# A change to a kernel

A Trainium2 kernel in raw Bass. Each change is traced through the code before it is run; then its result is given, and at the end why.

## The inputs

From the reference program:

~~~python
D_MODEL = 1024
BATCH = 1
SEQ = 256
DEPTH = 2
CTX_LEN = 256
GRID_W = 64
D_MIX = D_MODEL
DIFF_HEADS = 4
DIFF_HEAD_DIM = 32
DIFF_V_DIM = 2 * DIFF_HEAD_DIM
DIFF_WIDTH = DIFF_HEADS * DIFF_V_DIM
HGRN_HEADS = 4
HGRN_K = 128
HGRN_V = 128
HGRN_WIDTH = HGRN_HEADS * HGRN_V
HGRN_CHUNK = 32
SWA_Q_HEADS = 4
SWA_KV_HEADS = 2
SWA_GROUP = SWA_Q_HEADS // SWA_KV_HEADS
SWA_HEAD_DIM = 64
SWA_WIDTH = SWA_Q_HEADS * SWA_HEAD_DIM
WINDOW = 128
Q_BLOCK = 128
D_FF = 2816
N_EXPERTS = 8
TOP_K = 2
ROPE_BASE = 10000.0
NORM_EPS = 1e-6
IN_SIZES = (DIFF_WIDTH,) * 3 + (HGRN_WIDTH,) * 5 + (SWA_WIDTH, SWA_KV_HEADS * SWA_HEAD_DIM, SWA_KV_HEADS * SWA_HEAD_DIM)
D_IN = sum(IN_SIZES)
N_DENSE = (DEPTH + 1) // 2
N_MOE = DEPTH // 2
F32 = jnp.float32
kernel_name = 'hymba_style_diffusion_hybrid_trunk'
_drawn_inputs = setup_inputs
def setup_inputs(seed: int = 0) -> dict:
    key = jax.random.key(seed)
    ks = jax.random.split(key, 24)
    nrm = lambda k, shape, s: jax.random.normal(k, shape, F32) * s
    gain = lambda k, shape: 1.0 + 0.02 * jax.random.normal(k, shape, F32)
    return {
        'x': nrm(ks[0], (BATCH, SEQ, D_MODEL), 1.0),
        'c': nrm(ks[1], (BATCH, D_MODEL), 1.0),
        'ctx': nrm(ks[2], (BATCH, CTX_LEN, D_MODEL), 1.0),
        'c_ctx': nrm(ks[3], (D_MODEL,), 1.0),
        'ada_w': nrm(ks[4], (DEPTH, D_MODEL, 6 * D_MODEL), 0.5 * D_MODEL ** -0.5),
        'ada_b': nrm(ks[5], (DEPTH, 6 * D_MODEL), 0.02),
        'norm_mix_g': gain(ks[6], (DEPTH, D_MODEL)),
        'norm_ffn_g': gain(ks[7], (DEPTH, D_MODEL)),
        'w_in': nrm(ks[8], (DEPTH, D_MODEL, D_IN), D_MODEL ** -0.5),
        'w_out': nrm(ks[9], (DEPTH, D_MIX, D_MODEL), D_MIX ** -0.5),
        'diff_qk_norm_g': gain(ks[10], (DEPTH, 2, DIFF_HEAD_DIM)),
        'diff_lambda': nrm(ks[11], (DEPTH, 4, DIFF_HEAD_DIM), 0.1),
        'diff_subln_g': gain(ks[12], (DEPTH, DIFF_V_DIM)),
        'hgrn_lb_logits': nrm(ks[13], (2, DEPTH, HGRN_WIDTH), 0.5),
        'hgrn_norm_g': gain(ks[14], (DEPTH, HGRN_V)),
        'swa_qk_norm_g': gain(ks[15], (DEPTH, 2, SWA_HEAD_DIM)),
        'swa_sink': nrm(ks[16], (DEPTH, SWA_Q_HEADS), 0.5),
        'ffn_w1': nrm(ks[17], (N_DENSE, D_MODEL, D_FF), D_MODEL ** -0.5),
        'ffn_w3': nrm(ks[18], (N_DENSE, D_MODEL, D_FF), D_MODEL ** -0.5),
        'ffn_w2': nrm(ks[19], (N_DENSE, D_FF, D_MODEL), D_FF ** -0.5),
        'moe_router': nrm(ks[20], (N_MOE, D_MODEL, N_EXPERTS), D_MODEL ** -0.5),
        'moe_w1': nrm(ks[21], (N_MOE, N_EXPERTS, D_MODEL, D_FF), D_MODEL ** -0.5),
        'moe_w3': nrm(ks[22], (N_MOE, N_EXPERTS, D_MODEL, D_FF), D_MODEL ** -0.5),
        'moe_w2': nrm(ks[23], (N_MOE, N_EXPERTS, D_FF, D_MODEL), D_FF ** -0.5),
    }
def setup_inputs(seed=0):
    import zlib
    import numpy as np
    out = dict(_drawn_inputs(seed))
    spreads = {}
    factors = {'norm_mix_g': 6.389,
     'norm_ffn_g': 3.872,
     'diff_qk_norm_g': 8.0,
     'diff_lambda': 2.712,
     'diff_subln_g': 50.52,
     'hgrn_lb_logits': 8.0,
     'hgrn_norm_g': 6.904,
     'swa_qk_norm_g': 8.0,
     'swa_sink': 8.0}
    for name, (base, spread) in spreads.items():
        noise = np.random.default_rng([zlib.crc32(name.encode()), seed]).standard_normal(out[name].shape)
        drawn = base * np.exp(spread * noise) if base else spread * noise
        out[name] = jnp.asarray(drawn.astype(out[name].dtype))
    for name, factor in factors.items():
        out[name] = (out[name] * factor).astype(out[name].dtype)
    return out
~~~

## The kernel

This version passes the check below. Parts that the changes do not touch are left out, as marked.

~~~python
from contextlib import ExitStack
import math
import numpy as np
import concourse.bass as bass
import concourse.mybir as mybir
F32 = mybir.dt.float32
U8 = mybir.dt.uint8
I32 = mybir.dt.int32
ALU = mybir.AluOpType
ACT = mybir.ActivationFunctionType
AX = mybir.AxisListType
P = 128
D = 1024
KC = D // P
NT = 4
CTX_TILES, LAT_TILES = (0, 1), (2, 3)
DEPTH = 2
# ... lines 18 to 24 left out
NH = 4
C_AQK, C_AV, C_BQ, C_BI, C_BFF, C_BFB, C_BG, C_C = 0, 512, 768, 1280, 1792, 2304, 2816, 3328
# ... lines 27 to 81 left out
def trunk(nc, t):
    ctx = ExitStack()
    with ctx:
# ... lines 85 to 87 left out
        def S(name):
            if name not in sems:
                sems[name] = ctx.enter_context(nc.semaphore(name))
            return sems[name]
        X = sb("X", [P, NT, D])
# ... lines 93 to 95 left out
        ARENA = sb("ARENA", [P, 161 * 256])
        MT = sb("MT", [P, 6, KC, 2])
        SC = sb("SC", [P, KC, 2])
        CIN = sb("CIN", [P, KC, 2])
        GMIX = sb("GMIX", [P, DEPTH, KC])
        GFFN = sb("GFFN", [P, DEPTH, KC])
        QKG = sb("QKG", [P, DEPTH, 2, 32])
        SUBG = sb("SUBG", [P, DEPTH, 64])
        HNG = sb("HNG", [P, DEPTH, 128])
        SQKG = sb("SQKG", [P, DEPTH, 2, 64])
        SINK = sb("SINK", [P, DEPTH, NH])
        NSINK = sb("NSINK", [P, DEPTH, NH])
        LBL = sb("LBL", [P, 2, DEPTH, NH])
        LBT = sb("LBT", [P, 6, 2, NH])
        LAM = sb("LAM", [P, DEPTH, 6])
# ... lines 111 to 114 left out
        def B(i):
            return PS[:, i, :]
        def kc(name, w=None):
            return K[:, K_AT[name]:K_AT[name] + (w or K_WIDTH[name])]
        ident = kc(K_ID)
        def A(at, *shape):
            n = int(np.prod(shape))
            a = int(at * 256)
            v = ARENA[:, a:a + n]
            names = "abcde"[:len(shape)]
            if len(shape) == 1:
                return v
            return v.rearrange(f"p ({' '.join(names)}) -> p {' '.join(names)}", **dict(zip(names[1:], shape[1:])))
        HT = A(0, KC, 512)
        ST = [A(0, NH, 512), A(8, NH, 512)]
        Q = A(16, NH, 512)
        QP = [A(24, NH, 512), A(32, NH, 512)]
        KE = [A(40, NH, 512), A(48, NH, 512)]
        FG = [A(56, NH, 512), A(64, NH, 512)]
        TB = [A(108, 1024), A(112, 1024)]
        SST = A(56, 3, 2, NH, P)
        KDT = A(68, 2, NH, P)
        V = A(72, NT, 512)
        G = A(80, NT, 512)
        AQK = A(88, NT, 512)
        AV = A(96, NT, 256)
        CQKV = A(100, NT, 512)
        MIX = A(108, NT, D)
        XN = A(24, NT, D)
        TMP = A(108, NT, 512)
        TMP2 = A(116, NT, 512)
# ... lines 146 to 156 stand in the diff
        ADAB = A(0, 512)
        MROW = A(2, 2, 512)
        ACTT = A(16, FC, 512)
        FTMP = A(61, 8, 512)
        in_layer0 = {
            "adab_loaded": 16, "ada_mm": 12, "ada_row": 12, "ada_spread": 12, "ada_cp": 12,
            "proj_mm": 8 * NT, "proj_act": 4 * NT, "proj_dve": 4 * NT,
            "qk_sq": 2, "qk_ss": 2, "qk_ms": 2, "qk_rstd": 2, "qk_x": 1 + NT, "qk_gained": 4, "qk_turned": 12,
            "qk_rotated": 4,
            "s_kt": 6, "s_kd": 6, "s_kv": 6, "s_st": 6 * NH, "s_o": NT, "t_tp": 7,
            "a_msk": 2 * 2 * NH, "o_tp": KC, "o_mt_act": KC // 2, "o_mt_dve": KC // 2, "o_gated": 2 * NT,
            "o_added": 2 * NT, "out_mm": 2 * NT}
# ... lines 169 to 171 left out
        for step in ("s", "mx", "nb", "exp", "r", "ratio", "p", "pt", "at", "pv", "o"):
            in_layer0["a_" + step] = 2 * NH * NT
        def since(L, name):
            return L * in_layer0[name]
        plan, index = [], {}
        def item(key, pieces, release):
            index[key] = len(plan)
            plan.append((pieces, release))
        def cols(w, a, n):
            return w.rearrange("(k p) n -> p k n", p=P)[:, :, a:a + n]
        def proj_units(L):
# ... lines 183 to 191 stand in the diff
            return out
        for L in range(DEPTH):
            for j in range(12):
                item(("ada", L, j), [(slice(0, 512), cols(t["ada_w"][L], 512 * j, 512))], ("ada_mm", since(L, "ada_mm") + j + 1))
            units = proj_units(L)
            for key in dict.fromkeys(u[0] for u in units):
                c0, w = next((u[3], u[4]) for u in units if u[0] == key)
                last = max(i for i, u in enumerate(units) if u[0] == key)
                if key == "c":
                    pieces = [(slice(64 * n, 64 * n + 64), cols(t["w_in"][L], C_C + 64 * h, 64))
                              for n, h in enumerate((0, 2, 1, 3))]
                    pieces.append((slice(256, 512), cols(t["w_in"][L], C_C + 256, 256)))
                else:
                    pieces = [(slice(0, w), cols(t["w_in"][L], c0, w))]
                item((key, L), pieces, ("proj_mm", since(L, "proj_mm") + last + 1))
            n_out = NT if L == 0 else 2
# ... lines 208 to 221 left out
        def slot_full(eng, key):
            n = index[key]
            eng.wait_ge(S(f"ring_full{n % 2}"), full[n])
# ... lines 225 to 227 left out
        def stage_end(eng, me):
            eng.drain().then_inc(S(f"{me}_stage_done"), 1)
            stage_count[me] += 1
            for other in ENG:
                if other != me:
                    eng.wait_ge(S(f"{other}_stage_done"), stage_count[me])
        def rng(L):
            return (0, 1) if L < DEPTH - 1 else (1,)
        def tiles(L):
            return range(NT) if L < DEPTH - 1 else LAT_TILES
        block = ctx.enter_context(nc.Block())
        def pe_ada(pe, L):
            for j in range(13):
# ... lines 241 to 252 left out
                if j >= 1:
# ... lines 254 to 261 left out
                    else:
                        for c in range(4):
                            mm = pe.matmul(B(4)[:, 2 * c:2 * c + 2], MROW[0:2, i % 2, P * c:P * c + P],
                                           ident[0:2, 0:2], start=True, stop=True)
                    mm.then_inc(S("ada_spread"), 1)
        def act_ada(act, L):
# ... lines 268 to 286 left out
        def norm_tiles(L, which):
            return list(range(NT)) if which == 0 else list(tiles(L))
        def act_norm(act, L, which):
            n, tt, v = "norm_", norm_tiles(L, which), 2 * L + which
            for x in tt:
                act.activation(A(0, D), X[:, x, :], ACT.Square,
                               accum_out=STAT[:, 0, x:x + 1]).then_inc(S(n + "ss"), 1)
                act.wait_ge(S(n + "ss"), 4 * v + tt.index(x) + 1)
            for k in range(1, KC, 2):
                act.wait_ge(S(n + "tp"), KC * v + k + 1)
                for r in sorted({x // 2 for x in tt}):
                    act.activation(HT[:, k, 256 * r:256 * r + 256], B(k % 4)[:, 256 * r:256 * r + 256], ACT.Identity,
                                   bias=MT[:, 3 * which, k, r:r + 1],
                                   scale=MT[:, 3 * which + 1, k, r:r + 1]).then_inc(S(n + "ht_act"), 1)
        def pool_norm(pool, L, which):
            n, tt, v = "norm_", norm_tiles(L, which), 2 * L + which
            a, b = tt[0], tt[-1] + 1
            pool.wait_ge(S(n + "ss"), 4 * v + len(tt))
            pool.tensor_scalar(STAT[:, 1, a:b], STAT[:, 0, a:b], 1.0 / D, EPS, ALU.mult, ALU.add).then_inc(S(n + "ms"), 1)
            pool.wait_ge(S(n + "ms"), v + 1)
            pool.tensor_tensor(STAT[:, 2, a:b], STAT[:, 1, a:b], NEGH[:, 0:b - a], ALU.pow).then_inc(S(n + "rstd"), 1)
# ... lines 308 to 318 left out
        def pe_norm(pe, L, which):
            n, tt, v = "norm_", norm_tiles(L, which), 2 * L + which
            nr = len({x // 2 for x in tt})
            pe.wait_ge(S(n + "xn"), 4 * v + len(tt))
            for k in range(KC):
                if k >= 4:
                    pe.wait_ge(S(n + ("ht_act" if k % 2 else "ht_dve")), 8 * v + nr * ((k - 4) // 2 + 1))
                for x in tt:
                    mm = pe.transpose(B(k % 4)[:, P * x:P * x + P], XN[:, x, P * k:P * k + P], ident)
                mm.then_inc(S(n + "tp"), 1)
        def proj_places(L):
            seen = {"act": 0, "dve": 0}
            for key, u, kind, c0, w, eng in proj_units(L):
                i = seen[eng]
                seen[eng] += 1
                yield key, u, kind, w, eng, (0 if eng == "act" else 4) + i % 4, i
        def pe_proj(pe, L):
            last = None
            for key, u, kind, w, eng, bank, i in proj_places(L):
                if key != last:
                    slot = slot_full(pe, (key, L))
                    last = key
                if i >= 4:
                    pe.wait_ge(S(f"proj_{eng}"), since(L, f"proj_{eng}") + i - 3)
                for k in range(KC):
                    if kind == "T":
                        mm = pe.matmul(B(bank), slot[:, k, P * u:P * u + P], HT[:, k, :], start=k == 0, stop=k == KC - 1)
                    else:
                        mm = pe.matmul(B(bank)[:, 0:w], HT[:, k, P * u:P * u + P], slot[:, k, 0:w],
                                       start=k == 0, stop=k == KC - 1)
                mm.then_inc(S("proj_mm"), 1)
        def act_proj(act, L):
            for n, (key, u, kind, w, eng, bank, i) in enumerate(proj_places(L)):
                if eng != "act":
                    continue
                act.wait_ge(S("proj_mm"), since(L, "proj_mm") + n + 1)
                if key == "bq":
                    act.activation(Q[:, u, :], B(bank), ACT.Silu).then_inc(S("proj_act"), 1)
                elif key == "bg":
                    act.activation(G[:, u, :], B(bank), ACT.Silu).then_inc(S("proj_act"), 1)
                else:
# ... lines 360 to 369 stand in the diff
        def dve_qk(dve, L):
            n = "qk_"
            c3 = CQKV[:, :, 0:384]
            a3 = AQK.rearrange("p a (g d) -> p (a g) d", d=32)
            dve.tensor_tensor(TMP, AQK, AQK, ALU.mult).then_inc(S(n + "sq"), 1)
            dve.tensor_tensor(TMP2[:, :, 0:384], c3, c3, ALU.mult).then_inc(S(n + "sq"), 1)
            dve.wait_ge(S(n + "sq"), since(L, n + "sq") + 2)
            dve.tensor_reduce(STAT[:, 0, 0:64], TMP.rearrange("p a (g d) -> p (a g) d", d=32), AX.X, ALU.add).then_inc(S(n + "ss"), 1)
            dve.tensor_reduce(STAT[:, 0, 64:88].rearrange("p (a g) -> p a g", g=6),
                              TMP2[:, :, 0:384].rearrange("p a (g d) -> p a g d", d=64), AX.X, ALU.add).then_inc(S(n + "ss"), 1)
            dve.wait_ge(S(n + "rstd"), since(L, n + "rstd") + 2)
            dve.tensor_tensor(a3, a3, bc(STAT[:, 2, 0:64], 2, 32), ALU.mult).then_inc(S(n + "x"), 1)
            for x in range(NT):
                v = CQKV[:, x, 0:384].rearrange("p (g d) -> p g d", d=64)
                dve.tensor_tensor(v, v, bc(STAT[:, 2, 64 + 6 * x:70 + 6 * x], 2, 64), ALU.mult).then_inc(S(n + "x"), 1)
            dve.wait_ge(S(n + "x"), since(L, n + "x") + 1 + NT)
            for j in range(2):
                v = AQK[:, :, 256 * j:256 * j + 256].rearrange("p a (g d) -> p a g d", d=32)
                g = bc(bc(QKG[:, L, j, :], 1, 8), 1, NT)
                dve.tensor_tensor(v, v, g, ALU.mult).then_inc(S(n + "gained"), 1)
            for j, (a, b) in enumerate(((0, 256), (256, 384))):
                v = CQKV[:, :, a:b].rearrange("p a (g d) -> p a g d", d=64)
                g = bc(bc(SQKG[:, L, j, :], 1, (b - a) // 64), 1, NT)
                dve.tensor_tensor(v, v, g, ALU.mult).then_inc(S(n + "gained"), 1)
        def pool_qk(pool, L):
            n = "qk_"
            pool.wait_ge(S(n + "ss"), since(L, n + "ss") + 2)
            pool.tensor_scalar(STAT[:, 1, 0:64], STAT[:, 0, 0:64], 1.0 / 32, EPS, ALU.mult, ALU.add).then_inc(S(n + "ms"), 1)
            pool.tensor_scalar(STAT[:, 1, 64:88], STAT[:, 0, 64:88], 1.0 / 64, EPS, ALU.mult, ALU.add).then_inc(S(n + "ms"), 1)
            pool.wait_ge(S(n + "ms"), since(L, n + "ms") + 2)
            pool.tensor_tensor(STAT[:, 2, 0:64], STAT[:, 1, 0:64], NEGH[:, :], ALU.pow).then_inc(S(n + "rstd"), 1)
            pool.tensor_tensor(STAT[:, 2, 64:88], STAT[:, 1, 64:88], NEGH[:, 0:24], ALU.pow).then_inc(S(n + "rstd"), 1)
            pool.wait_ge(S(n + "gained"), since(L, n + "gained") + 4)
            for x in LAT_TILES:
                for src, dim, g, kcos, ksin in ((AQK[:, x, :], 32, 16, K_C32, K_S32),
                                                (CQKV[:, x, 0:384], 64, 6, K_C64, K_S64)):
                    c = kc(kcos)[:, dim * (x - 2):dim * (x - 1)]
                    s = kc(ksin)[:, dim * (x - 2):dim * (x - 1)]
                    nf = dim // 4
                    w = g * dim
                    v = src.rearrange("p (g d) -> p g d", d=dim)
                    turned = TMP2[:, x, 0:w].rearrange("p (g h b f) -> p g h b f", h=2, b=2, f=nf)
                    halves = src.rearrange("p (g h b f) -> p g h b f", h=2, b=2, f=nf)
                    sh = s.rearrange("p (h b f) -> p h b f", h=2, b=2)
                    for b in range(2):
                        pool.tensor_tensor(turned[:, :, :, b, :], halves[:, :, :, 1 - b, :],
                                           bc(sh[:, :, b, :], 1, g), ALU.mult).then_inc(S(n + "turned"), 1)
                    pool.tensor_tensor(TMP[:, x, 0:w].rearrange("p (g d) -> p g d", d=dim), v, bc(c, 1, g),
                                       ALU.mult).then_inc(S(n + "turned"), 1)
                    k = 3 * (2 * (x - 2) + (0 if dim == 32 else 1) + 1)
                    pool.wait_ge(S(n + "turned"), since(L, n + "turned") + k)
                    pool.tensor_tensor(src, TMP[:, x, 0:w], TMP2[:, x, 0:w], ALU.add).then_inc(S(n + "rotated"), 1)
# ... lines 422 to 427 stand in the diff
                                      ALU.mult, ALU.add).then_inc(S(n + "f"), 1)
                    eng.tensor_scalar(KE[d][:, h, :], KE[d][:, h, :], LBT[:, 5, d, h:h + 1], None,
                                      ALU.mult).then_inc(S(n + "f"), 1)
                eng.wait_ge(S(n + "f"), since(L, n + "f") + 2 * NH)
            eng.tensor_tensor(QP[d], Q, FG[d], ALU.mult).then_inc(S(n + "qp"), 1)
            eng.wait_ge(S(n + "qp"), since(L, n + "qp") + 1)
        def hgrn_double(eng, L, d, n_level):
            n = f"h{d}_"
            m = LEVELS[n_level]
            nb = NH * 512 // m
# ... lines 438 to 441 left out
            early, late = (0, 1) if d == 0 else (1, 0)
            qv = QP[d].rearrange("p a b -> p (a b)").rearrange("p (b h m) -> p b h m", h=2, m=m)
            kv = KE[d].rearrange("p a b -> p (a b)").rearrange("p (b h m) -> p b h m", h=2, m=m)
            eng.wait_ge(S(n + "mm"), since(L, n + "mm") + n_level + 2)
            eng.tensor_tensor(qv[:, :, late, :], qv[:, :, late, :], bc(tv[:, :, early], 2, m), ALU.mult).then_inc(S(n + "upd"), 1)
            eng.tensor_tensor(kv[:, :, early, :], kv[:, :, early, :], bc(tv[:, :, late], 2, m), ALU.mult).then_inc(S(n + "upd"), 1)
            eng.tensor_tensor(new, tv[:, :, 0], tv[:, :, 1], ALU.mult).then_inc(S(n + "upd"), 1)
# ... lines 449 to 454 stand in the diff
                    pe.wait_ge(S(n + "qp"), since(L, n + "qp") + 1)
                    if n_level >= 1:
                        pe.wait_ge(S(n + "upd"), since(L, n + "upd") + 3 * n_level)
                    if n_level >= 0:
                        pe.wait_ge(S(n + "taken"), since(L, n + "taken") + n_level + 1)
                    for h in range(NH):
                        for x in ts:
                            c = slice(P * x, P * x + P)
                            q = Q if n_level < 0 else QP[d]
                            mm = pe.matmul(B(4 * d + h)[:, c], KE[d][:, h, c], q[:, h, c], start=True, stop=True)
                    mm.then_inc(S(n + "mm"), 1)
        def dve_take(dve, L, d, n_level):
            n = f"h{d}_"
            ts = list(tiles(L))
            a, nt = P * ts[0], len(ts)
            dve.wait_ge(S(n + "mm"), since(L, n + "mm") + n_level + 2)
            if n_level < 0:
                for h in range(NH):
                    src = B(4 * d + h)[:, a:].rearrange("p (x t) -> p x t", t=P)
                    dst = ST[d][:, h, a:].rearrange("p (x t) -> p x t", t=P)
                    ins = dve.tensor_tensor(dst, src, bc(ident, 1, nt), ALU.mult)
            else:
                for h in range(NH):
                    src = B(4 * d + h)[:, a:].rearrange("p (x t) -> p x t", t=P)
                    dst = ST[d][:, h, a:].rearrange("p (x t) -> p x t", t=P)
                    dve.wait_ge(S(n + "taken"), since(L, n + "taken") + n_level + 1)
# ... lines 481 to 487 stand in the diff
                dve_take(dve, L, 0, n_level)
                hgrn_double(dve, L, 0, n_level)
                dve_take(dve, L, 1, n_level)
        def pool_levels(pool, L):
# ... lines 492 to 497 stand in the diff
            for i in range(3):
                b0 = 4 * (i % 2)
                for d in range(2):
                    x = ORDER[d][i]
                    for h in range(NH):
                        mm = pe.transpose(B(b0 + d)[:, P * h:P * h + P], KE[d][:, h, P * x:P * x + P], ident)
                    mm.then_inc(S(n + "kt"), 1)
                for d in range(2):
                    x = ORDER[d][i]
                    pe.wait_ge(S(n + "kd"), since(L, n + "kd") + 2 * i + d + 1)
                    if i >= 2:
                        pe.wait_ge(S(n + "st"), since(L, n + "st") + 2 * NH * (i - 1))
                    for h in range(NH):
# ... lines 511 to 513 left out
            pe.wait_ge(S(n + "st"), since(L, n + "st") + 6 * NH)
            for j, x in enumerate(tiles(L)):
                c = slice(P * x, P * x + P)
                for h in range(NH):
# ... lines 518 to 527 left out
        def act_states(act, L):
# ... lines 529 to 536 left out
        def dve_states(dve, L):
            n = "s_"
            for i in range(3):
                for d in range(2):
                    x = ORDER[d][i]
                    dve.wait_ge(S(n + "kv"), since(L, n + "kv") + 2 * i + d + 1)
                    if i:
                        dve.wait_ge(S(n + "st"), since(L, n + "st") + 2 * NH * i)
                    for h in range(NH):
# ... lines 546 to 548 left out
                        else:
                            total = TB[d][:, NT * h + x:NT * h + x + 1]
# ... lines 551 to 555 left out
        def out_rows(L):
            ts = list(tiles(L))
            return slice(ts[0], ts[-1] + 1), len(ts)
        def dve_post(dve, L, name, c0, dim, gain, extra):
# ... lines 560 to 564 left out
            sq = OT[:, rows, 0:w]
# ... lines 566 to 590 left out
        def units(L):
            return [(kind, h, x) for x in tiles(L) for h in range(NH) for kind in "DW"]
        def keys(x):
# ... lines 594 to 596 left out
        def pe_qkt(pe, L):
            n = "t_"
            for b in range(7):
                for x in range(NT):
                    src = AQK[:, x, P * b:P * b + P] if b < 4 else CQKV[:, x, P * (b - 4):P * (b - 3)]
                    mm = pe.transpose(B(b)[:, P * x:P * x + P], src, ident)
                mm.then_inc(S(n + "tp"), 1)
        def act_qkt(act, L):
            for b in range(0, 7, 2):
                act.wait_ge(S("t_tp"), since(L, "t_tp") + b + 1)
                act.activation(QKT[:, b, :] if b < 4 else CT[:, b - 4, :], B(b), ACT.Copy)
        def dve_qkt(dve, L):
            for b in range(1, 7, 2):
                dve.wait_ge(S("t_tp"), since(L, "t_tp") + b + 1)
# ... lines 611 to 617 stand in the diff
                        pe.wait_ge(S(n + "exp"), since(L, n + "exp") + s - 1)
                    c, nk = slice(P * x, P * x + P), keys(x)
                    if kind == "D":
                        for m in range(2):
                            g = 2 * h + m
                            r = slice(32 * (g % 4), 32 * (g % 4) + 32)
                            mm = pe.matmul(B(2 * (s % 2) + m)[:, 0:nk], QKT[r, g // 4, c], QKT[r, 2 + g // 4, 0:nk],
                                           start=True, stop=True)
                    else:
# ... lines 627 to 642 stand in the diff
                        pe.wait_ge(S(n + "o"), since(L, n + "o") + u - 1)
                    nk = keys(x) // P
                    for k in range(nk):
                        v = AV[:, k, 64 * h:64 * h + 64] if kind == "D" else CQKV[:, k, 384 + 64 * (h // 2):448 + 64 * (h // 2)]
                        mm = pe.matmul(B(6 + u % 2)[:, 0:64], AT[:, u % 2, P * k:P * k + P], v, start=k == 0, stop=k == nk - 1)
# ... lines 648 to 673 stand in the diff
                        act.wait_ge(S(n + "pv"), since(L, n + "pv") + u - 1)
# ... lines 675 to 681 stand in the diff
                    dve.wait_ge(S(n + "s"), since(L, n + "s") + s + 1)
                    if kind == "D":
                        dve.tensor_reduce(AST[:, 0, s, :], PS[:, 2 * (s % 2):2 * (s % 2) + 2, 0:nk], AX.X,
                                          ALU.max).then_inc(S(n + "mx"), 1)
                        dve.wait_ge(S(n + "mx"), since(L, n + "mx") + s + 1)
                        dve.tensor_scalar(AST[:, 1, s, :], AST[:, 0, s, :], -(32 ** -0.5), None,
                                          ALU.mult).then_inc(S(n + "nb"), 1)
                    else:
                        src = B(2 * (s % 2))[:, 0:nk]
                        if x in LAT_TILES:
                            w = masked(L, s)
                            if w >= 2:
                                before = [i for i, (k, _, y) in enumerate(us) if k == "W" and y in LAT_TILES][w - 2]
                                dve.wait_ge(S(n + "exp"), since(L, n + "exp") + before + 1)
                            dst = MSK[:, w % 2, :]
                            o = 384 if x == 2 else 256
                            dve.tensor_tensor(dst[:, o:o + P], src[:, o:o + P], kc(K_SWA)[:, P * (x - 2):P * (x - 1)],
                                              ALU.add).then_inc(S(n + "msk"), 1)
                            if x == 2:
                                dve.tensor_copy(dst[:, 0:384], src[:, 0:384]).then_inc(S(n + "msk"), 1)
                            else:
                                dve.tensor_copy(dst[:, 0:256], src[:, 0:256])
                                dve.tensor_copy(dst[:, 384:512], src[:, 384:512]).then_inc(S(n + "msk"), 1)
                            dve.wait_ge(S(n + "msk"), since(L, n + "msk") + 2 * (w + 1))
                            src = dst
                        dve.tensor_reduce(AST[:, 0, s, 0:1], src, AX.X, ALU.max).then_inc(S(n + "mx"), 1)
                        dve.wait_ge(S(n + "mx"), since(L, n + "mx") + s + 1)
                        dve.tensor_scalar(AST[:, 1, s, 0:1], AST[:, 0, s, 0:1], -(64 ** -0.5), NSINK[:, L, h:h + 1],
                                          ALU.mult, ALU.min).then_inc(S(n + "nb"), 1)
                if 1 <= s <= len(us):
                    u = s - 1
                    kind, h, x = us[u]
                    nk = keys(x)
                    dve.wait_ge(S(n + "exp"), since(L, n + "exp") + u + 1)
                    if kind == "D":
                        dve.reciprocal(AST[:, 4, u, :], AST[:, 2, u, :]).then_inc(S(n + "r"), 1)
                        dve.wait_ge(S(n + "r"), since(L, n + "r") + u + 1)
# ... lines 719 to 726 stand in the diff
                        dve.wait_ge(S(n + "ratio"), since(L, n + "ratio") + u + 1)
# ... lines 728 to 735 stand in the diff
                    dve.tensor_scalar(MIX[:, x, c:c + 64], B(6 + u % 2)[:, 0:64], AST[:, 4, u, 0:1], None,
                                      ALU.mult).then_inc(S(n + "o"), 1)
        def pe_out(pe, L):
            n, ts = "o_", list(tiles(L))
            for k in range(KC):
                if k >= 4:
                    pe.wait_ge(S(n + ("mt_act" if k % 2 else "mt_dve")), since(L, n + ("mt_act" if k % 2 else "mt_dve")) + (k - 4) // 2 + 1)
                for x in ts:
                    mm = pe.transpose(B(k % 4)[:, P * x:P * x + P], MIX[:, x, P * k:P * k + P], ident)
# ... lines 745 to 747 left out
            for h in range(2):
                slot = slot_full(pe, ("out", L, h))
                for j, x in enumerate(ts):
                    i = len(ts) * h + j
# ... lines 752 to 754 left out
        def act_out(act, L):
            n, ts = "o_", list(tiles(L))
            for k in range(1, KC, 2):
                act.wait_ge(S(n + "tp"), since(L, n + "tp") + k + 1)
                act.activation(HT[:, k, P * ts[0]:], B(k % 4)[:, P * ts[0]:], ACT.Copy).then_inc(S(n + "mt_act"), 1)
        def dve_out(dve, L):
            n, ts = "o_", list(tiles(L))
            for k in range(0, KC, 2):
                dve.wait_ge(S(n + "tp"), since(L, n + "tp") + k + 1)
                dve.tensor_copy(HT[:, k, P * ts[0]:], B(k % 4)[:, P * ts[0]:]).then_inc(S(n + "mt_dve"), 1)
            for h in range(2):
                for j, x in enumerate(ts):
                    i = len(ts) * h + j
# ... lines 768 to 774 left out
        def pe_ffn(pe):
            for n, (f0, w) in enumerate(FT):
                for key, b0, sem, ev in (("w1", 0, "ffn_u_mm", "ffn_u"), ("w3", 4, "ffn_v_mm", "ffn_act")):
                    slot = slot_full(pe, (key, n))
# ... lines 779 to 785 left out
            for n in range(6):
                slot = slot_full(pe, ("w2", n)).rearrange("p k n -> p (k n)")
                for c in range(4 * n, min(4 * n + 4, FC)):
                    for x in range(NT):
# ... lines 790 to 842 left out
        def dve_route(dve):
            step = [0]
            def then(ins):
                step[0] += 1
                ins.then_inc(S("r_step"), 1)
# ... lines 848 to 882 left out
        def act_route(act):
            act.wait_ge(S("r_sel"), 1)
            act.activation(RV[:, 5, :], RV[:, 4, :], ACT.Exp).then_inc(S("r_exp"), 1)
# ... lines 886 to 888 left out
        def rounds(eng, body):
            n = eng.value_load(NROUND[0:1, 0:1], min_val=1, max_val=2)
            with eng.Fori(0, n) as c:
                with eng.Fori(0, N_EXP) as e:
                    body(c * N_EXP + e, e, c)
        def sp_moe(sp):
            for other in ENG:
                sp.wait_ge(S(f"{other}_stage_done"), MOE_STAGE)
# ... lines 897 to 907 left out
        def pe_moe(pe):
# ... lines 909 to 911 left out
            def body(i, e, c):
# ... lines 913 to 935 left out
                for g in range(6 + 1):
                    if g < 6:
# ... lines 938 to 942 left out
                        for f in range(4 * g, min(4 * g + 4, FC)):
                            mm = pe.transpose(B(TBK[g])[:, P * (f % 4):P * (f % 4) + P], UA[:, P * f:P * f + P], ident)
# ... lines 945 to 956 left out
                for x in range(2):
                    mm = pe.transpose(B(4)[:, P * x:P * x + P], PG[:, x, :], ident)
# ... lines 959 to 967 left out
        def act_moe(act):
            def body(i, e, c):
                for k in range(4, KC):
# ... lines 971 to 973 left out
                    act.activation(HE[:, k, :], B(6 + k // 4)[:, P * (k % 4):P * (k % 4) + P], ACT.Identity,
                                   bias=MT[:, 3, k, 1:2], scale=MT[:, 4, k, 1:2]).then_inc(S("m_he_act"), 1)
# ... lines 976 to 1040 left out
        for L in range(DEPTH):
# ... lines 1042 to 1046 left out
        def dve_setup(dve):
            step = [0]
            def then(ins):
                step[0] += 1
                ins.then_inc(S("setup_step"), 1)
# ... lines 1052 to 1060 left out
            for L in range(DEPTH):
# ... lines 1062 to 1073 left out
            for L in range(DEPTH):
                lam_init = 0.8 - 0.6 * math.exp(-0.3 * L)
                then(dve.tensor_tensor(LAM[:, L, 4:5], LAM[:, L, 3:4], LAM[:, L, 2:3], ALU.subtract))
                then(dve.tensor_scalar(LAM[:, L, 5:6], LAM[:, L, 4:5], -lam_init, None, ALU.add))
        def act_setup(act):
            act.wait_ge(S("small_loaded"), 16 * len(SMALL))
            act.activation(SC[:, :, :], CIN[:, :, :], ACT.Silu)
            act.wait_ge(S("lb_ready"), 1)
            act.wait_ge(S("lam_ready"), 1)
# ... lines 1083 to 1090 stand in the diff
                sp.dma_start(dst, src, allow_slow_non_contiguous=True).then_inc(S("small_loaded"), 16)
            for n, (pieces, _) in enumerate(plan):
                key = next(k for k, v in index.items() if v == n)
                if key[0] == "ada" and key[2] == 0:
                    L = key[1]
                    for other in ENG:
                        sp.wait_ge(S(f"{other}_stage_done"), ADA_STAGE(L))
                    sp.dma_start(ADAB[0:12, :], t["ada_b"][L].rearrange("(a n) -> a n", n=512)).then_inc(
# ... lines 1099 to 1101 left out
                for where, src in pieces:
                    if where is None:
                        rows = min(4, FC - 4 * src)
                        dst = RING[n % 2].rearrange("p k n -> p (k n)")[:, 0:rows * D].rearrange("p (c n) -> p c n", n=D)
                        w = t["ffn_w2"][0][4 * P * src:4 * P * src + rows * P, :].rearrange("(c p) n -> p c n", p=P)
                    else:
                        dst, w = RING[n % 2][:, :, where], src
                    sp.dma_start(dst, w).then_inc(S(f"ring_full{n % 2}"), 16)
            sp_moe(sp)
            sp.wait_ge(S("x_done"), 1)
            sp.dma_start(t["out"][0].rearrange("(a p) n -> p a n", p=P), X[:, 2:4, :]).then_inc(S("stored"), 16)
            sp.wait_ge(S("stored"), 16)
        @block.tensor
# ... lines 1115 to 1121 stand in the diff
                    stage_end(pe, "pe")
                pe_norm(pe, L, 1)
                if L == 0:
                    pe.wait_ge(S("norm_ht_act"), 16)
                    pe.wait_ge(S("norm_ht_dve"), 16)
                    pe_ffn(pe)
                else:
                    pe.wait_ge(S("norm_ht_act"), 28)
                    pe.wait_ge(S("norm_ht_dve"), 28)
                    pe_route(pe)
                stage_end(pe, "pe")
            pe_moe(pe)
        @block.scalar
        def _(act):
# ... lines 1136 to 1142 stand in the diff
                    stage_end(act, "act")
                act_norm(act, L, 1)
                if L == 0:
                    act_ffn(act)
                else:
                    act_route(act)
                stage_end(act, "act")
            act_moe(act)
        @block.gpsimd
# ... lines 1152 to 1158 stand in the diff
                    stage_end(pool, "pool")
                pool_norm(pool, L, 1)
                stage_end(pool, "pool")
        @block.vector
        def _(dve):
            dve_setup(dve)
            stage_end(dve, "dve")
            for L in range(DEPTH):
                lam_init = 0.8 - 0.6 * math.exp(-0.3 * L)
                dve_ada(dve, L)
# ... lines 1169 to 1178 stand in the diff
                stage_end(dve, "dve")
                dve_qkt(dve, L)
                dve_post(dve, L, "hp", 256, 128, HNG[:, L, :], None)
                stage_end(dve, "dve")
                dve_att(dve, L)
                stage_end(dve, "dve")
                dve_post(dve, L, "dp", 0, 64, SUBG[:, L, :], 1.0 - lam_init)
                stage_end(dve, "dve")
                dve_out(dve, L)
                stage_end(dve, "dve")
# ... lines 1189 to 1193 left out
                stage_end(dve, "dve")
# ... lines 1195 to 1214 left out
~~~

## The check

Each version is built for the chip and then run in the instruction-level simulator with its race detector on. The run must end, and the outputs must be finite and agree with the reference within bounds. A version can fail by a data race, a semaphore race, a deadlock, NaN or inf, wrong values, a read of memory that it has not written, or a refusal by the build. The simulator fills memory that was never written with NaN and refuses most reads of bytes that still belong to an earlier tile.

## Change 1, to the kernel above

~~~diff
--- before.py
+++ after.py
@@ -146,11 +146,11 @@
         RING = [A(129, KC, 512), A(145, KC, 512)]
         QKT = A(0, 4, 512)
         CT = A(8, 3, 512)
-        EX = A(24, 2, 2, 512)
-        AT = A(32, 2, 512)
-        MSK = A(36, 2, 512)
-        OT = A(40, NT, 512)
-        AST = A(48, 6, 32, 2)
+        EX = A(24, 4, 2, 512)
+        AT = A(40, 2, 512)
+        MSK = A(44, 2, 512)
+        OT = A(48, NT, 512)
+        AST = A(56, 6, 32, 2)
         LAMV = A(0, DEPTH, 4, 32)
         MASKF = A(60, 2 * len(LEVELS) * P)
         YT = A(24, 2, 512)
@@ -183,9 +183,9 @@
             out = []
             lat = LAT_TILES if L == DEPTH - 1 else range(NT)
             for key, kind, c0, w, eng in (
-                    ("bq", "T", C_BQ, 512, "act"), ("aqk", "N", C_AQK, 512, "dve"),
-                    ("bff", "T", C_BFF, 512, "act"), ("c", "N", C_C, 512, "dve"),
-                    ("bfb", "T", C_BFB, 512, "act"), ("bi", "N", C_BI, 512, "dve"),
+                    ("bff", "T", C_BFF, 512, "act"), ("aqk", "N", C_AQK, 512, "dve"),
+                    ("bfb", "T", C_BFB, 512, "act"), ("c", "N", C_C, 512, "dve"),
+                    ("bq", "T", C_BQ, 512, "act"), ("bi", "N", C_BI, 512, "dve"),
                     ("bg", "N", C_BG, 512, "act"), ("av", "N", C_AV, 256, "dve")):
                 for u in (lat if key == "bg" else range(4)):
                     out.append((key, u, kind, c0, w, eng))
@@ -360,10 +360,10 @@
                     d = 0 if key == "bff" else 1
                     act.activation(FG[d][:, u, :], B(bank), ACT.Sigmoid)
                     act.activation(KE[d][:, u, :], B(bank), ACT.Sigmoid, scale=-1.0).then_inc(S("proj_act"), 1)
-        def dve_proj(dve, L):
+        def dve_proj(dve, L, keys):
             dst = {"aqk": AQK, "c": CQKV, "bi": V, "av": AV}
             for n, (key, u, kind, w, eng, bank, i) in enumerate(proj_places(L)):
-                if eng != "dve":
+                if key not in keys:
                     continue
                 dve.wait_ge(S("proj_mm"), since(L, "proj_mm") + n + 1)
                 dve.tensor_copy(dst[key][:, u, :], B(bank)[:, 0:w]).then_inc(S("proj_dve"), 1)
@@ -422,6 +422,7 @@
                     pool.wait_ge(S(n + "rotated"), since(L, n + "rotated") + k // 3)
         def hgrn_gates(eng, L, d):
             n = f"h{d}_"
+            eng.wait_ge(S("proj_act"), since(L, "proj_act") + 3 * NH)
             if L > 0:
                 for h in range(NH):
                     eng.tensor_scalar(FG[d][:, h, :], FG[d][:, h, :], LBT[:, 5, d, h:h + 1], LBT[:, 4, d, h:h + 1],
@@ -449,6 +450,8 @@
             eng.wait_ge(S(n + "upd"), since(L, n + "upd") + 3 * (n_level + 1))
         def pe_levels(pe, L):
             ts = list(tiles(L))
+            pe.wait_ge(S("proj_act"), since(L, "proj_act") + 3 * NH + len(ts))
+            pe.wait_ge(S("proj_dve"), since(L, "proj_dve") + 4 * NT)
             for n_level in range(-1, len(LEVELS)):
                 for d in range(2):
                     n = f"h{d}_"
@@ -481,7 +484,7 @@
                     ins = dve.copy_predicated(dst, bc(M8[:, d, n_level, :], 1, nt), src)
             ins.then_inc(S(n + "taken"), 1)
         def dve_levels(dve, L):
-            hgrn_gates(dve, L, 0)
+            dve.wait_ge(S("qk_rotated"), since(L, "qk_rotated") + 4)
             dve_take(dve, L, 0, -1)
             dve_take(dve, L, 1, -1)
             for n_level in range(len(LEVELS)):
@@ -492,6 +495,12 @@
             hgrn_gates(pool, L, 1)
             for n_level in range(len(LEVELS)):
                 hgrn_double(pool, L, 1, n_level)
+        def pe_mix_in(pe, L):
+            pe_proj(pe, L)
+            pe_levels(pe, L)
+        def pool_mix_in(pool, L):
+            pool_qk(pool, L)
+            pool_levels(pool, L)
         ORDER = [(0, 1, 2, 3), (1, 0, 3, 2)]
         def pe_states(pe, L):
             n = "s_"
@@ -611,7 +620,7 @@
                 dve.tensor_copy(QKT[:, b, :] if b < 4 else CT[:, b - 4, :], B(b))
         def pe_att(pe, L):
             n, us = "a_", units(L)
-            for s in range(len(us) + 2):
+            for s in range(len(us) + 3):
                 if s < len(us):
                     kind, h, x = us[s]
                     if s >= 2:
@@ -627,16 +636,16 @@
                         r = slice(64 * (h // 2), 64 * (h // 2) + 64)
                         mm = pe.matmul(B(2 * (s % 2))[:, 0:nk], CT[r, h % 2, c], CT[r, 2, 0:nk], start=True, stop=True)
                     mm.then_inc(S(n + "s"), 1)
-                if 1 <= s <= len(us):
-                    u = s - 1
+                if 2 <= s < len(us) + 2:
+                    u = s - 2
                     pe.wait_ge(S(n + "p"), since(L, n + "p") + u + 1)
                     if u >= 2:
                         pe.wait_ge(S(n + "at"), since(L, n + "at") + u - 1)
                     for k in range(keys(us[u][2]) // P):
-                        mm = pe.transpose(B(4 + u % 2)[:, P * k:P * k + P], EX[:, u % 2, 0, P * k:P * k + P], ident)
+                        mm = pe.transpose(B(4 + u % 2)[:, P * k:P * k + P], EX[:, u % 4, 0, P * k:P * k + P], ident)
                     mm.then_inc(S(n + "pt"), 1)
-                if s >= 2:
-                    u = s - 2
+                if s >= 3:
+                    u = s - 3
                     kind, h, x = us[u]
                     pe.wait_ge(S(n + "at"), since(L, n + "at") + u + 1)
                     if u >= 2:
@@ -648,26 +657,26 @@
                     mm.then_inc(S(n + "pv"), 1)
         def act_att(act, L):
             n, us = "a_", units(L)
-            for s in range(len(us) + 1):
+            for s in range(len(us) + 2):
                 if s < len(us):
                     kind, h, x = us[s]
                     nk = keys(x)
                     act.wait_ge(S(n + "nb"), since(L, n + "nb") + s + 1)
-                    if s >= 2:
-                        act.wait_ge(S(n + "pt"), since(L, n + "pt") + s - 1)
+                    if s >= 4:
+                        act.wait_ge(S(n + "pt"), since(L, n + "pt") + s - 3)
                     if kind == "D":
                         for m in range(2):
-                            ins = act.activation(EX[:, s % 2, m, 0:nk], B(2 * (s % 2) + m)[:, 0:nk], ACT.Exp,
+                            ins = act.activation(EX[:, s % 4, m, 0:nk], B(2 * (s % 2) + m)[:, 0:nk], ACT.Exp,
                                                  bias=AST[:, 1, s, m:m + 1], scale=32 ** -0.5,
                                                  accum_out=AST[:, 2, s, m:m + 1])
                     else:
                         src = MSK[:, masked(L, s) % 2, :] if x in LAT_TILES else B(2 * (s % 2))[:, 0:nk]
                         act.activation(AST[:, 3, s, 0:1], SINK[:, L, h:h + 1], ACT.Exp, bias=AST[:, 1, s, 0:1])
-                        ins = act.activation(EX[:, s % 2, 0, 0:nk], src, ACT.Exp, bias=AST[:, 1, s, 0:1],
+                        ins = act.activation(EX[:, s % 4, 0, 0:nk], src, ACT.Exp, bias=AST[:, 1, s, 0:1],
                                              scale=64 ** -0.5, accum_out=AST[:, 2, s, 0:1])
                     ins.then_inc(S(n + "exp"), 1)
-                if s >= 1:
-                    u = s - 1
+                if s >= 2:
+                    u = s - 2
                     nk = keys(us[u][2])
                     act.wait_ge(S(n + "pt"), since(L, n + "pt") + u + 1)
                     if u >= 2:
@@ -675,7 +684,7 @@
                     act.activation(AT[:, u % 2, 0:nk], B(4 + u % 2)[:, 0:nk], ACT.Copy).then_inc(S(n + "at"), 1)
         def dve_att(dve, L):
             n, us = "a_", units(L)
-            for s in range(len(us) + 3):
+            for s in range(len(us) + 4):
                 if s < len(us):
                     kind, h, x = us[s]
                     nk = keys(x)
@@ -719,8 +728,8 @@
                         dve.tensor_scalar(AST[:, 5, u, 0:1], AST[:, 4, u, 1:2], AST[:, 2, u, 0:1], LAM[:, L, 5:6],
                                           ALU.mult, ALU.mult).then_inc(S(n + "ratio"), 1)
                         dve.wait_ge(S(n + "ratio"), since(L, n + "ratio") + u + 1)
-                        e = EX[:, u % 2, 0, 0:nk]
-                        dve.scalar_tensor_tensor(out=e, in0=EX[:, u % 2, 1, 0:nk], scalar=AST[:, 5, u, 0:1], in1=e,
+                        e = EX[:, u % 4, 0, 0:nk]
+                        dve.scalar_tensor_tensor(out=e, in0=EX[:, u % 4, 1, 0:nk], scalar=AST[:, 5, u, 0:1], in1=e,
                                                  op0=ALU.mult, op1=ALU.add).then_inc(S(n + "p"), 1)
                     else:
                         dve.tensor_tensor(AST[:, 5, u, 0:1], AST[:, 2, u, 0:1], AST[:, 3, u, 0:1], ALU.add).then_inc(S(n + "ratio"), 1)
@@ -728,8 +737,8 @@
                         dve.reciprocal(AST[:, 4, u, 0:1], AST[:, 5, u, 0:1]).then_inc(S(n + "r"), 1)
                         dve.wait_ge(S(n + "r"), since(L, n + "r") + u + 1)
                         dve.tensor_copy(AST[:, 3, u, 1:2], AST[:, 4, u, 0:1]).then_inc(S(n + "p"), 1)
-                if s >= 3:
-                    u = s - 3
+                if s >= 4:
+                    u = s - 4
                     kind, h, x = us[u]
                     dve.wait_ge(S(n + "pv"), since(L, n + "pv") + u + 1)
                     c = (0 if kind == "D" else 768) + 64 * h
@@ -1083,8 +1092,8 @@
             act.activation(LAM[:, :, 2:4], LAM[:, :, 0:2], ACT.Exp)
             act.activation(LBT[:, 1:3, :, :], LBT[:, 1:3, :, :], ACT.Exp).then_inc(S("setup_exp"), 1)
         def ADA_STAGE(L):
-            return 1 + 11 * L
-        MOE_STAGE = 1 + 11 * DEPTH
+            return 1 + 9 * L
+        MOE_STAGE = 1 + 9 * DEPTH
         @block.sync
         def _(sp):
             for dst, src in SMALL:
@@ -1115,7 +1124,7 @@
         def _(pe):
             stage_end(pe, "pe")
             for L in range(DEPTH):
-                for stage in (pe_ada, lambda e, l: pe_norm(e, l, 0), pe_proj, None, pe_levels, pe_states, pe_qkt,
+                for stage in (pe_ada, lambda e, l: pe_norm(e, l, 0), pe_mix_in, pe_states, pe_qkt,
                               pe_att, None, pe_out):
                     if stage:
                         stage(pe, L)
@@ -1136,7 +1145,7 @@
             act_setup(act)
             stage_end(act, "act")
             for L in range(DEPTH):
-                for stage in (act_ada, lambda e, l: act_norm(e, l, 0), act_proj, None, None, act_states, act_qkt,
+                for stage in (act_ada, lambda e, l: act_norm(e, l, 0), act_proj, act_states, act_qkt,
                               act_att, None, act_out):
                     if stage:
                         stage(act, L)
@@ -1152,7 +1161,7 @@
         def _(pool):
             stage_end(pool, "pool")
             for L in range(DEPTH):
-                for stage in (None, lambda e, l: pool_norm(e, l, 0), None, pool_qk, pool_levels, None,
+                for stage in (None, lambda e, l: pool_norm(e, l, 0), pool_mix_in, None,
                               lambda e, l: pool_post(e, l, "hp", 128), None, lambda e, l: pool_post(e, l, "dp", 64), None):
                     if stage:
                         stage(pool, L)
@@ -1169,10 +1178,11 @@
                 stage_end(dve, "dve")
                 dve_norm(dve, L, 0)
                 stage_end(dve, "dve")
-                dve_proj(dve, L)
-                stage_end(dve, "dve")
+                dve_proj(dve, L, ("aqk", "c"))
                 dve_qk(dve, L)
-                stage_end(dve, "dve")
+                dve_proj(dve, L, ("bi",))
+                hgrn_gates(dve, L, 0)
+                dve_proj(dve, L, ("av",))
                 dve_levels(dve, L)
                 stage_end(dve, "dve")
                 dve_states(dve, L)
~~~

### Trace

1. Hunks in order.
 - Arena: EX grows to `A(24, 4, 2, 512)`; AT goes to 40, MSK to 44, OT to 48, AST to 56.
 - `proj_units`: the act order becomes bff, bfb, bq, bg.
 - `dve_proj` takes `keys`.
 - `hgrn_gates` gains a wait on `proj_act`; `pe_levels` gains waits on `proj_act` and `proj_dve`.
 - `dve_levels` loses `hgrn_gates` and gains a wait on `qk_rotated`.
 - `pe_mix_in` and `pool_mix_in` are new.
 - Attention: transposes move one step later, as do PV and output; EX is indexed `% 4`.
 - ADA_STAGE and MOE_STAGE use 9 per layer.
 - Engine tables: proj, qk and levels become one stage. The DVE runs proj(aqk, c), qk, proj(bi), gates 0, proj(av), levels.

2. Arena, in units of 256 floats. EX holds 4096 floats, 24 to 40. AT is 40 to 44, MSK 44 to 48, OT 48 to 56. AST holds 384 floats, 56 to 57.5. QKT and CT occupy 0 to 14, and MIX starts at 108. Of the old tenants of 24 to 72, QP, KE, FG, SST and KDT serve levels and states, which end at a stage boundary before the printed uses in attention. Lines of `act_states` and `dve_post` are left out, so an OT access there cannot be read. No overlap is visible.

3. Stage count. PE's tuple has ada, norm, mix_in, states, qkt, att, None, out: eight `stage_end`s, and the FFN or route one makes nine. Act and pool tuples have eight entries each, plus one. The DVE has ada, norm, mix, states, qkt with post, att, post, out, plus one. `1 + 9 * L` agrees on all four engines.

4. Projection counts. Unit order for L=0 is bff 0-3, aqk 4-7, bfb 8-11, c 12-15, bq 16-19, bi 20-23, bg 24-27, av 28-31. `dve_proj` still enumerates all of `proj_places`, so n stays right when it is called by key. DVE key order aqk, c, bi, av matches i = 0..15, so the count of `proj_dve` is right. `proj_act` at 3 * NH = 12 covers bff, bfb and bq, hence FG, KE and Q. The FG activation carries no increment, but the KE one after it does, and the ScalarE queue is strict FIFO by the Trainium skill's PSUM page. For L=1, bg has two units, so `3 * NH + len(ts)` = 14, which is exactly the total. The ring plan is built from the same `proj_units`.

5. Can the merged stage deadlock? PE at bi (i = 8..11) needs `proj_dve` 5..8, all from c, which the DVE copies before `dve_qk`. Inside `dve_qk` the DVE waits for `qk_rstd`, for which pool needs only `qk_ss`. PE at av (i = 12..15) needs 9..12, from bi, copied before the gates. The gates need `proj_act` 12, from bq, which PE issues before bi. Pool waits for `gained`, which the DVE gives before bi. There is no cycle.

6. Does `dve_take` overwrite HT, since ST occupies the same 0 to 16? It waits for `h{d}_mm`, incremented by PE after all of `pe_proj`; matmuls complete in program order by the TensorE page of the Trainium skill. TB (108 to 116) lies over TMP. The DVE waits `qk_rotated` + 4 before any take, and pool's last `pool.wait_ge(S(n + "rotated"), ...)` precedes its gates. PSUM banks 0 to 7 are reused by `pe_levels` only after `proj_act` and `proj_dve` are complete. All three close on those waits.

7. The removed block between `dve_proj` and `dve_qk` was `stage_end`, which held `eng.drain()` and the cross-engine waits. What now orders the copies before the reads on the same engine? The writes are `dve.tensor_copy(dst[key][:, u, :], B(bank)[:, 0:w]).then_inc(S("proj_dve"), 1)`. The first reads are `dve.tensor_tensor(TMP, AQK, AQK, ALU.mult)` and `dve.tensor_tensor(TMP2[:, :, 0:384], c3, c3, ALU.mult)`. Nothing on the DVE waits on `proj_dve`.

8. AQK first. Its copies are i = 0..3. For c with u=3 (i = 7), PE waits `proj_dve` ≥ 4 before its matmuls, and the DVE then waits `proj_mm` ≥ 16 for that unit. So all four AQK copies are known complete, through PE, before the copy of c3 is issued. AQK is ordered.

9. CQKV next. Its copies are i = 4..7. PE learns of them only at bi, i = 8..11, and the DVE waits for a bi matmul only after `dve_qk`. Between the u=3 copy into `CQKV[:, 3, :]` and the read of `c3 = CQKV[:, :, 0:384]` stands one instruction, the AQK square, and no wait at all. The first later wait, on `qk_sq`, comes after the read. The copies for u=0..2 are no better covered: i = 4 is awaited by PE at bi u=0.

10. Is a wait needed on one engine? The VectorE page of the Trainium skill states that the drain between ops does not make a same-engine read after write safe, and that a semaphore is what AWS's compiler also treats as needed. It reports that one intervening DVE op removed the staleness in a measurement, so values might come out right; that is not an ordering that a detector sees. The kernel pays for such waits throughout: `act_norm` waits `norm_ss` merely to rewrite its scratch, `dve_qk` waits `qk_sq` before its reduces, `dve_take` waits `taken` before `copy_predicated`. The read of `c3` is therefore an unordered pair.

11. Attention, briefly.
 - EX slot s % 4: exp s waits `pt` ≥ s - 3, so unit s - 4 is transposed; for s=4 that is unit 0.
 - PE at s=5 transposes u=3 after `p` ≥ 4, given by DVE step 4, and after `at` ≥ 2, given by act step 3.
 - PV of u=2 waits `at` ≥ 3, given by act step 4, whose `pt` ≥ 3 came at PE step 4. It also waits `o` ≥ 1, given by DVE step 4.
 - Last trips: PE's s = len + 2 does PV of len - 1, and the DVE's s = len + 3 stores it. For L=0 len is 32.
 - Banks 4 + u % 2 and 6 + u % 2 remain guarded by `at` and `o`.
 No cycle and no stale slot follows.

12. Other same-engine neighbours on the DVE: bi writes V and av writes AV, both read after a stage end. The gates read FG and KE from act, behind `proj_act`. `dve_levels` follows gates that end in a wait on `qp`. Nothing further opens.

13. Weighing. Slots, stage numbers and counts agree, and the waits form no cycle. The one open place is the DVE's read of CQKV directly after its own c copies, once the stage end is gone. It is met in layer 0 on every schedule, because no semaphore path joins the two. The forecast is a data race on CQKV; the remaining doubt is whether the detector treats the in-order DVE queue as ordering enough.

Verdict before the run: it fails with a data race (chance of passing: 24 in 100).

### Result

The version failed with a data race.

~~~text
RaceCondition: Single-core race (core 0)
READ(ARENA) without proper synchronization with prior op WRITE(ARENA) which is DVE instruction #56, but this READ is only synchronized with DVE instructions through #55.
Prior Instruction I-5293 : DVE TensorCopy wait:S[proj_mm]>=13 out=[dt.float32@ARENA_set+25600:[[41216, 128], [1, 512]]] in=[dt.float32@PS_set+2048:[[4096, 128], [1, 512]]]  update:S[proj_dve]++1
Current Instruction I-5301 : DVE TensorTensor out=[dt.float32@ARENA_set+29696:[[41216, 128], [512, 4], [1, 384]]] in=[dt.float32@ARENA_set+25600:[[41216, 128], [512, 4], [1, 384]], dt.float32@ARENA_set+25600:[[41216, 128], [512, 4], [1, 384]]] op=AluOpType.mult  update:S[qk_sq]++1
~~~

## Trying a fix

Step 9 found this: `proj_mm`>=13 with offset 25600 = 100 * 256 marks I-5293 as the u=0 copy into CQKV, DVE #56; I-5301 is the `c3` square, synchronized only through #55. The repair must make `dve_qk` wait for all eight `proj_dve` increments.

~~~diff
--- before.py
+++ after.py
@@ -370,4 +370,5 @@
         def dve_qk(dve, L):
             n = "qk_"
+            dve.wait_ge(S("proj_dve"), since(L, "proj_dve") + 2 * NT)
             c3 = CQKV[:, :, 0:384]
             a3 = AQK.rearrange("p a (g d) -> p (a g) d", d=32)
~~~

The count 2 * NT is four AQK plus four CQKV copies, and `since` adds 16 for layer 1, so both squares follow every copy. All eight increments come from instructions already issued on the DVE, whose matmuls need no later DVE work, so no deadlock arises. V and AV copies are read only after a stage end. What remains is a second fault in the merged stage or the moved arena, likely only in a left-out line. Chance of passing: 85 in 100.

The patched version passed the check.

The pass confirms that the wait before the two squares closes the reported pair, and the merged stage and the moved arena showed no second fault in the simulator; the patched version was not run on a chip. The patch cures the fault. It orders slightly more than the pair needs: the AQK square, already covered, now waits for the `c` copies too. The merged stage stays, and no other printed place needs mending.

## Why change 1 failed

The deciding rule is in the Trainium skill's VectorE page: issue order on one engine does not make a read after write safe. Before the change, the `stage_end` between `dve_proj` and `dve_qk` supplied the order with `eng.drain()`.

Harm on a chip is unclear: that page measured that one intervening DVE op removed the staleness, and the AQK square stands between.

The trace in hindsight. The forecast of a data race on CQKV was right, by the real cause. Steps 7 to 10 decided it, and they hold.

The doubt in step 13, whether the in-order DVE queue counts as ordering, is settled: the checker does not accept it. The patched version's pass supports the closings of steps 5, 6 and 11 in the simulator. Step 2 left any OT access in `act_states` and `dve_post` open where their lines are left out; the pass showed no fault there.

To carry over. When a stage boundary with a drain is removed between writes and reads on the same VectorE queue, check that a semaphore wait, or a drain that stays, covers each write before its first read. Count which writes an indirect wait through another engine really reaches, since here it covered AQK but not CQKV.
